# A change to a kernel

A Trainium2 kernel in raw Bass. Each change is traced through the code before it is run; then its result is given, and at the end why.

## The inputs

From the reference program:

~~~python
D_MODEL = 1024
BATCH = 1
SEQ = 1024
DEPTH = 1
DEC_BATCH = 1
DEC_SEQ = 32
PAST_LEN = 256
CHUNK = 64
N_META = 16
A_HEADS = 8
A_KV_HEADS = 2
A_GROUP = A_HEADS // A_KV_HEADS
A_HEAD_DIM = 64
A_Q = A_HEADS * A_HEAD_DIM
A_KV = A_KV_HEADS * A_HEAD_DIM
IDX_HEADS = 8
IDX_DIM = 64
IDX_Q = IDX_HEADS * IDX_DIM
TOPK_MAX = 256
Q_BLOCK = 128
B_HEADS = 4
B_KEY_DIM = 128
B_VAL_DIM = 128
B_KW = B_HEADS * B_KEY_DIM
B_WIDTH = B_HEADS * B_VAL_DIM
REC_BLOCK = 16
D_FF = 2816
ALPHA = (2.0 * DEPTH) ** 0.25
BETA = (8.0 * DEPTH) ** -0.25
LN_EPS = 1e-5
RMS_EPS = 1e-6
NEG_INF = -1e30
IN_SPLIT = (A_Q, A_KV, A_KV, IDX_Q, IDX_DIM, IDX_HEADS, B_KW, B_KW, B_WIDTH, B_WIDTH, D_MODEL, D_MODEL)
IN_TOTAL = A_Q + 2 * A_KV + IDX_Q + IDX_DIM + IDX_HEADS + 2 * B_KW + 2 * B_WIDTH + 2 * D_MODEL
kernel_name = 'hybrid_dsa_hgrn2_streaming_step'
_drawn_inputs = setup_inputs
def setup_inputs(seed: int = 0) -> dict:
    key = jax.random.key(seed)
    ks = iter(jax.random.split(key, 64))
    def nrm(shape, scale=1.0):
        return jax.random.normal(next(ks), shape, jnp.float32) * scale
    din = D_MODEL ** -0.5
    in_scales = (din, din, din * BETA, din, din, din, din, din, din * BETA, din, din, din)
    w_in = jnp.concatenate([nrm((DEPTH, D_MODEL, n), s) for n, s in zip(IN_SPLIT, in_scales)], axis=-1)
    return {
        'x_prompt': nrm((BATCH, SEQ, D_MODEL)),
        'x_sample': nrm((DEC_BATCH, DEC_SEQ, D_MODEL)),
        'cache_k': nrm((DEPTH, DEC_BATCH, PAST_LEN, A_KV_HEADS, A_HEAD_DIM)),
        'cache_v': nrm((DEPTH, DEC_BATCH, PAST_LEN, A_KV_HEADS, A_HEAD_DIM), BETA),
        'cache_kidx': nrm((DEPTH, DEC_BATCH, PAST_LEN, IDX_DIM)),
        'state_hgrn': nrm((DEPTH, DEC_BATCH, B_HEADS, B_KEY_DIM, B_VAL_DIM), 0.5),
        'meta': nrm((N_META, D_MODEL)),
        'ln1_g': 1.0 + nrm((DEPTH, D_MODEL), 0.02),
        'ln1_b': nrm((DEPTH, D_MODEL), 0.02),
        'ffn1_wg': nrm((DEPTH, D_MODEL, D_FF), din),
        'ffn1_wu': nrm((DEPTH, D_MODEL, D_FF), din),
        'ffn1_wd': nrm((DEPTH, D_FF, D_MODEL), (D_FF ** -0.5) * BETA),
        'w_in': w_in,
        'lb_param': nrm((DEPTH + 1, B_KW), 0.1),
        'g_norm': 1.0 + nrm((DEPTH, B_HEADS, B_VAL_DIM), 0.02),
        'w_a_proj': nrm((DEPTH, A_Q, D_MODEL), (A_Q ** -0.5) * BETA),
        'w_b_proj': nrm((DEPTH, B_WIDTH, D_MODEL), (B_WIDTH ** -0.5) * BETA),
        'w_out': nrm((DEPTH, D_MODEL, D_MODEL), din * BETA),
        'ln2_g': 1.0 + nrm((DEPTH, D_MODEL), 0.02),
        'ln2_b': nrm((DEPTH, D_MODEL), 0.02),
        'ffn2_wg': nrm((DEPTH, D_MODEL, D_FF), din),
        'ffn2_wu': nrm((DEPTH, D_MODEL, D_FF), din),
        'ffn2_wd': nrm((DEPTH, D_FF, D_MODEL), (D_FF ** -0.5) * BETA),
        'ln3_g': 1.0 + nrm((DEPTH, D_MODEL), 0.02),
        'ln3_b': nrm((DEPTH, D_MODEL), 0.02),
    }
def setup_inputs(seed=0):
    import zlib
    import numpy as np
    out = dict(_drawn_inputs(seed))
    spreads = {}
    factors = {'cache_k': 5.162,
     'cache_v': 3.524,
     'cache_kidx': 3.097,
     'state_hgrn': 3.796,
     'g_norm': 33.451,
     'ln2_g': 7.743,
     'ln2_b': 16.633,
     'ln3_g': 22.963,
     'ln3_b': 23.809}
    for name, (base, spread) in spreads.items():
        noise = np.random.default_rng([zlib.crc32(name.encode()), seed]).standard_normal(out[name].shape)
        drawn = base * np.exp(spread * noise) if base else spread * noise
        out[name] = __import__('jax').numpy.asarray(drawn.astype(out[name].dtype))
    for name, factor in factors.items():
        out[name] = (out[name] * factor).astype(out[name].dtype)
    return out
~~~

## The kernel

This version passes the check below. Parts that the changes do not touch are left out, as marked.

~~~python
import math
from contextlib import ExitStack
import concourse.bass as bass
from concourse import mybir
F32 = mybir.dt.float32
F32R = mybir.dt.float32r
BF16 = mybir.dt.bfloat16
I32 = mybir.dt.int32
ALU = mybir.AluOpType
ACT = mybir.ActivationFunctionType
AX = mybir.AxisListType
P = 128
D = 1024
KD = D // P
N_META, SEQ, DEC, PAST = 16, 1024, 32, 256
LP = N_META + SEQ
T = LP + DEC
# ... lines 18 to 25 left out
HEADS, DH = 8, 64
# ... lines 27 to 31 left out
BH, DK = 4, 128
RB = 80
NRB = LP // RB
# ... lines 35 to 50 left out
class Core:
    IDENT, Y, H_HI, H_LO = 0, 512, 34816, 69120
    UP_RAW, UP_HI, UP_LO, DN_RAW, DN_HI, DN_LO = 103424, 119808, 136192, 152576, 160768, 168960
    HID_HI, HID_LO, GATE, PROD, NORM, SPARE, END = 177152, 185728, 194304, 197376, 200448, 210304, 212832
    SCORE, KK, RQ, AK, AV, DIST0 = 119808, 160768, 177920, 195072, 199360, 203648
# ... lines 56 to 66 left out
    def at(self, offset, name, shape, dtype=F32):
        return self.nc.alloc_sbuf_tensor_at(name, shape, dtype, offset=BASE + offset)
    def ps(self, stack, name, shape):
        return stack.enter_context(self.nc.psum_tensor(name, shape, F32))
# ... lines 71 to 75 left out
        at = self.next
# ... lines 77 to 80 left out
    t0, n = TT[tile]
    a, b = max(t0, r0), min(t0 + n, r1)
    return (a - t0, b - a, a - r0) if b > a else None
def store_rows(eng, rows, prompt, sample, signal):
    full = LP // P
    rest = LP - full * P
    eng.dma_start(prompt[0:full * P, :].rearrange("(n p) m -> p n m", p=P), rows[:, 0:full, :]).then_inc(signal, 16)
    eng.dma_start(prompt[full * P:LP, :], rows[0:rest, full, :]).then_inc(signal, 16)
    eng.dma_start(sample, rows[rest:rest + DEC, full, :]).then_inc(signal, 16)
    return 48
class Load:
    SLOT = [0, 1, 0, 1, 0, 1, 0, 0, 0]
    BEFORE = {2: 0, 3: 1, 4: 2, 5: 3, 6: 4, 7: 6, 8: 7}
    def __init__(self, c, dram):
# ... lines 95 to 97 left out
        with ExitStack() as st:
            c.ps(st, "ld_others", [P, 4 * 512])
            self.psT = [c.ps(st, f"ld_ps{i}", [P, KD * P]) for i in (1, 0)][::-1]
# ... lines 101 to 103 left out
    def load(self, sp, t):
        for name, r0, r1 in (("meta", 0, N_META), ("x_prompt", N_META, LP), ("x_sample", LP, T)):
# ... lines 106 to 108 left out
    def identity(self, pool):
# ... lines 110 to 112 left out
        pool.affine_select(out=ident[:], in_=ident[:], compare_op=ALU.not_equal, fill=1.0, base=0,
                           pattern=[[-1, P]], channel_multiplier=1).then_inc(self.ident_ready, 1)
    def turn(self, pe, t):
        t0, n = TT[t]
        if t == 0:
            pe.wait_ge(self.ident_ready, 2)
        pe.wait_ge(self.x_in[t], 16 * sum(bool(token_rows(t, *r)) for r in ((0, N_META), (N_META, LP), (LP, T))))
# ... lines 120 to 129 left out
        t0, n = TT[t]
# ... lines 131 to 135 left out
    def rests(self, dve, t):
        dve.wait_ge(self.hi_done, t + 1)
        dve.wait_ge(self.y_done, t + 1)
        dve.tensor_tensor(self.cols(self.c.h_lo, t), self.cols(self.c.y, t), self.cols(self.c.h_hi, t).bitcast(F32),
                          ALU.subtract).then_inc(self.lo_done, 1)
class Norm:
# ... lines 142 to 157 left out
        t0, w = CHUNKS[n]
        return t[:, k0:k1, t0:t0 + w]
    def bank(self, n):
        return self.banks[n % 2][:, 0:CHUNKS[n][1]]
    def mean(self, pe, n):
# ... lines 163 to 165 left out
        for k in range(KD):
            mm = pe.matmul(self.bank(n), self.ones[:], self.cols(self.c.y, n, k, k + 1)[:, 0, :], start=k == 0, stop=k == KD - 1)
        mm.then_inc(self.mean_mm, 1)
    def variance(self, pe, n):
        pe.wait_ge(self.centred, 2 * n + 2)
        for p in range(4):
            x = 4 * n + p
            pe.wait_ge(self.sq_done, x + 1)
            for i in range(2):
                mm = pe.matmul(self.bank(n), self.ones[:], self.sq[:, x % 2, i, 0:CHUNKS[n][1]],
# ... lines 176 to 187 left out
    def deviation(self, act, n):
# ... lines 189 to 193 left out
        act.activation(self.sd[:, 0:CHUNKS[n][1]], self.bank(n), ACT.Sqrt, bias=self.eps[:]).then_inc(self.sd_done, 1)
    def heads(self, act, n):
        for q in range(2):
            act.wait_ge(self.scaled, 2 * n + q + 1)
            for k in range(4 * q, 4 * q + 4):
                y = self.cols(self.c.y, n, k, k + 1)
                act.activation(y, y, ACT.Identity, bias=self.beta[:, k:k + 1],
                               scale=self.gamma[:, k:k + 1]).then_inc(self.shifted, 1)
            act.wait_ge(self.shifted, KD * n + 4 * q + 4)
            act.activation(self.cols(self.c.h_hi, n, 4 * q, 4 * q + 4), self.cols(self.c.y, n, 4 * q, 4 * q + 4),
                           ACT.Copy).then_inc(self.hi_done, 1)
# ... lines 205 to 207 left out
    def rests(self, dve, n):
        for q in range(2):
            dve.wait_ge(self.hi_done, 2 * n + q + 1)
            dve.tensor_tensor(self.cols(self.c.h_lo, n, 4 * q, 4 * q + 4), self.cols(self.c.y, n, 4 * q, 4 * q + 4),
                              self.cols(self.c.h_hi, n, 4 * q, 4 * q + 4).bitcast(F32), ALU.subtract).then_inc(self.lo_done, 1)
    def centre(self, dve, n):
        dve.wait_ge(self.mean_mm, n + 1)
        w = CHUNKS[n][1]
        for q in range(2):
            y = self.cols(self.c.y, n, 4 * q, 4 * q + 4)
            dve.tensor_tensor(y, y, self.bank(n).unsqueeze(1).broadcast_to([P, 4, w]), ALU.subtract).then_inc(self.centred, 1)
# ... lines 219 to 228 left out
class Ffn:
# ... lines 230 to 232 left out
    def __init__(self, c, st, dram, name):
# ... lines 234 to 237 left out
        at = lambda o, n, s, d=F32: c.at(o, f"{name}_{n}", s, d)
# ... lines 239 to 241 left out
        self.up_lo = at(c.UP_LO, "up_lo", [P, 2, 2, KD, P], F32R)
# ... lines 243 to 246 left out
        ps = [c.ps(st, f"{name}_ps{'gu'[m]}{i}", [P, 512]) for i in range(3) for m in range(2)]
        self.ps_gate, self.ps_up = ps[0::2], ps[1::2]
        self.ps_dn = [c.ps(st, f"{name}_psd{i}", [P, 512]) for i in range(2)]
# ... lines 250 to 255 left out
    def load_up_first(self, sp, j):
        for i, w in enumerate((self.wg, self.wu)):
# ... lines 258 to 311 left out
    def up_half(self, pe, x, j, n, m, banks=3):
        t0, w = CHUNKS[n]
        ps = (self.ps_gate, self.ps_up)[m][x % banks]
        for k in range(KD):
            mm = product3(pe, ps[:, 0:w], self.up_hi[:, j, m, k, :], self.up_lo[:, j, m, k, :],
# ... lines 317 to 330 left out
        t0, w = CHUNKS[n]
# ... lines 332 to 356 left out
        t0, w = CHUNKS[n]
# ... lines 358 to 371 left out
        t0, w = CHUNKS[n]
# ... lines 373 to 390 left out
def front(c, block, dram, st):
# ... lines 392 to 454 left out
    def _(act):
# ... lines 456 to 478 left out
        norm.heads(act, 0)
    @block.vector
    def _(dve):
        for t in range(3):
            ld.rests(dve, t)
        f.rest_up(dve, 0, 0)
        f.rest_up(dve, 0, 1)
        for k, j, n in f.BY_CHUNK:
# ... lines 487 to 489 left out
            if k < 2:
                for t in range(3 * k + 3, 3 * k + 6):
                    ld.rests(dve, t)
# ... lines 493 to 508 left out
class LastNorm:
# ... lines 510 to 513 left out
    def __init__(self, c, dram, name):
# ... lines 515 to 524 left out
        with ExitStack() as st:
            pairs = [c.ps(st, f"{name}_psA{i}", [P, D]) for i in range(3)]
# ... lines 527 to 531 left out
    def stored(self, tile):
        R = self.ROWS
        return sum(bool(token_rows(t, *r)) for t in range(tile % R, tile + 1, R) for r in ((N_META, LP), (LP, T)))
# ... lines 535 to 537 left out
    def stores(self, sp):
        R = self.ROWS
        for t in range(self.NT):
            sp.wait_ge(self.shifted, t + 1)
            for dst, r0, r1 in ((self.dram["y_prompt"], N_META, LP), (self.dram["y_sample"], LP, T)):
# ... lines 543 to 548 left out
        t0, n = TT[t]
# ... lines 550 to 614 left out
QUERY_COLS = [(0, LP, DEC), (DEC, N_META, SEQ)]
class QueryStack:
    def __init__(self, c, name, stack, pairs):
        self.stack, self.pairs = stack, pairs
        self.hi_done, self.lo_done, self.crossed = (c.sem(f"{name}_{n}") for n in ("qhi", "qlo", "qx"))
    def parts(self, n, tile):
        for i, head in enumerate(self.pairs[n]):
            here, there = (slice(0, DH), slice(DH, P)) if i == 0 else (slice(DH, P), slice(0, DH))
            for at, t0, w in QUERY_COLS:
                yield here, there, head, slice(at, at + w), tile[here, t0:t0 + w]
    def heads(self, act, n, tile):
        for here, _, head, cols, q in self.parts(n, tile):
            act.activation(self.stack[here, head, cols], q, ACT.Copy).then_inc(self.hi_done, 1)
    def rests(self, dve, n, tile):
        for i, (here, _, head, cols, q) in enumerate(self.parts(n, tile)):
            dve.wait_ge(self.hi_done, 4 * n + i + 1)
            dve.tensor_tensor(q, q, self.stack[here, head, cols].bitcast(F32), ALU.subtract).then_inc(self.lo_done, 1)
        for i, (_, there, head, cols, q) in enumerate(self.parts(n, tile)):
            dve.wait_ge(self.lo_done, 4 * n + i + 1)
            dve.tensor_copy(self.stack[there, head, cols], q).then_inc(self.crossed, 1)
def product_stacked(pe, out, queries, k_hi, k_lo):
    pe.matmul(out, queries, k_hi, start=True, stop=False)
    return pe.matmul(out, queries, k_lo, start=False, stop=True)
class Projection:
    FIRST = 4
    def __init__(self, c, name, w, tiles, ps):
        self.c, self.w, self.tiles, self.banks = c, w.rearrange("(k p) m -> p k m", p=P), tiles, len(ps)
# ... lines 642 to 647 left out
        self.ps = ps
        self.loaded = [c.sem(f"{name}_loaded{i}") for i in range(2)]
        self.hi_done, self.lo_done, self.mm, self.drained = (
            c.sem(f"{name}_{n}") for n in ("hi_done", "lo_done", "mm", "drained"))
        F = self.FIRST
        order = [(n, i) for i in range(3) for n in range(F)] + [(n, i) for n in range(F, len(tiles)) for i in range(3)]
        self.at = {x: k for k, x in enumerate(order)}
# ... lines 655 to 657 left out
        for col, m, at in self.tiles[n]:
# ... lines 659 to 672 left out
    def multiply(self, pe, n, i):
        t0, w = CHUNKS[i]
        m = self.at[n, i]
        pe.wait_ge(self.lo_done, n + 1)
        if m >= self.banks:
            pe.wait_ge(self.drained, m - self.banks + 1)
        for k in range(KD):
            mm = product3(pe, self.ps[m % self.banks][:, 0:w], self.hi[self.buffer(n)][:, k, :], self.lo[self.buffer(n)][:, k, :],
                          self.c.h_hi[:, k, t0:t0 + w], self.c.h_lo[:, k, t0:t0 + w], k == 0, k == KD - 1)
        mm.then_inc(self.mm, 1)
    def drain(self, act, n, i, outs, func=ACT.Copy, scale=1.0):
        t0, w = CHUNKS[i]
        m = self.at[n, i]
        act.wait_ge(self.mm, m + 1)
        act.activation(outs[:, t0:t0 + w], self.ps[m % self.banks][:, 0:w], func, scale=scale).then_inc(self.drained, 1)
# ... lines 688 to 690 left out
    at, out = 0, {}
# ... lines 692 to 699 left out
PROJECTED = ([("iq", j) for j in range(4)] + [("ik", 0)] + [("f", j) for j in range(4)] + [("rq", j) for j in range(4)]
# ... lines 701 to 703 left out
COLUMN = {"iq": C_IQ, "ik": C_IK, "f": C_BF, "rq": C_BQ, "ak": C_AK, "av": C_AV, "ga": C_GA, "gb": C_GB, "bi": C_BI, "bg": C_BG}
# ... lines 705 to 718 left out
class Decay:
# ... lines 720 to 737 left out
    def per_block(self, t):
        return t[:, 0:LP].rearrange("p (n t) -> p n t", t=RB)
# ... lines 740 to 743 left out
    def constants(self, pool):
# ... lines 745 to 749 left out
        pool.memset(keep[:, LP:LP + 1], 0.0).then_inc(self.cst, 1)
        pool.affine_select(out=causal[:], in_=causal[:], compare_op=ALU.is_ge, fill=0.0, base=0,
                           pattern=[[1, RB]], channel_multiplier=-1).then_inc(self.cst, 1)
# ... lines 753 to 769 left out
        h, t0 = self.quarters[n % self.NQ]
# ... lines 771 to 781 left out
    def sums(self, dve, h):
        fx, kk, rest, d, g = self.fx, self.kk, self.rest, self.d, self.g
        b_mid, b_end, NRT = self.b_mid, self.b_end, self.NRT
        base = 7 * h
# ... lines 786 to 792 left out
        dve.wait_ge(d, base + 2)
        rows = self.per_block(fx[:, h, :])
        for out, a, b in ((b_mid, RB // 2, LP + DEC // 2), (b_end, RB - 1, T - 1)):
            dve.tensor_copy(out[:, h, 0:NRB], rows[:, :, a]).then_inc(d, 1)
            dve.tensor_copy(out[:, h, NRB:NRT], fx[:, h, b:b + 1]).then_inc(d, 1)
        dve.wait_ge(d, base + 6)
        dve.tensor_scalar(fx[:, h, LP:T], fx[:, h, LP:T], b_mid[:, h, NRB:NRT], None, ALU.subtract).then_inc(d, 1)
        dve.wait_ge(d, base + 7)
        dve.tensor_tensor(rows, rows, b_mid[:, h, 0:NRB].unsqueeze(2).broadcast_to([P, NRB, RB]),
                          ALU.subtract).then_inc(self.scanned, 1)
        if h == BH - 1:
            base = 7 * BH
            dve.tensor_tensor(g[:, :, 0:NRT], b_end[:], b_mid[:], ALU.subtract).then_inc(d, 1)
            dve.tensor_copy(g[:, :, NRT:NRT + 1], b_mid[:, :, NRB:NRT]).then_inc(d, 1)
            dve.wait_ge(d, base + 2)
            dve.tensor_tensor(g[:, :, 0:NRB - 1], g[:, :, 0:NRB - 1], b_mid[:, :, 1:NRB], ALU.add).then_inc(self.g_done, 1)
    def scale_quarter(self, dve, n):
        h, t0 = self.quarters[n % self.NQ]
# ... lines 811 to 813 left out
class Recurrence:
# ... lines 815 to 828 left out
    def span(self, m):
        return (m * RB, RB) if m < NRB else (LP, DEC)
# ... lines 831 to 840 left out
        t0, w = self.span(n)
# ... lines 842 to 847 left out
        t0, w = self.span(n)
# ... lines 849 to 853 left out
        t0, w = self.span(n)
# ... lines 855 to 861 left out
        t0, w = self.span(n)
# ... lines 863 to 869 left out
        t0, w = self.span(n)
# ... lines 871 to 885 left out
    def keep_turned(self, act, n, dst, done, turned):
        t0, w = self.span(n)
# ... lines 888 to 891 left out
        act.activation(dst[0:w, n % 2, :], self.ps_kv[0:w, :], ACT.Copy).then_inc(done, 1)
    def sample_state_grown(self, dve):
        by_head = self.by_head
        dve.wait_ge(self.st_in, 16)
        dve.memset(self.state[:, 0], 0.0).then_inc(self.zero_done, 1)
        dve.tensor_tensor(by_head(self.sample_state[:]), by_head(self.sample_state[:]),
                          self.g[:, :, self.NRT:self.NRT + 1].broadcast_to([P, BH, DK]), ALU.mult).then_inc(self.st_done, 1)
    def mask(self, dve, n):
        t0, w = self.span(n)
        dve.wait_ge(self.att_mm, n + 1)
        if n >= 2:
            dve.wait_ge(self.out_mm, n - 1)
        dst = self.att[0:w, n % 2, 0:BH * w]
        dve.tensor_scalar(dst, self.ps_ao[0:w, 0:BH * w], 1e30, -1e30, ALU.min, ALU.max).then_inc(self.bounded, 1)
        dve.wait_ge(self.bounded, n + 1)
        dve.tensor_tensor(self.by_head(dst), self.by_head(dst),
                          self.causal[0:w, 0:w].unsqueeze(1).broadcast_to([w, BH, w]), ALU.mult).then_inc(self.att_done, 1)
    def add(self, dve, n):
        by_head = self.by_head
        dve.wait_ge(self.st_mm, n + 1)
        dve.wait_ge(self.st_done, n + 1)
        if n == 0:
            dve.wait_ge(self.zero_done, 1)
        dve.tensor_tensor(self.grown_state[:], self.state[:, n % 2] if n < NRB else self.sample_state[:], self.ps_u[:],
                          ALU.add).then_inc(self.sum_done, 1)
        dve.wait_ge(self.sum_done, n + 1)
        if n >= 1:
            dve.wait_ge(self.out_mm, n)
        dve.tensor_tensor(by_head(self.state[:, 1 - n % 2]), by_head(self.grown_state[:]),
                          self.g[:, :, n:n + 1].broadcast_to([P, BH, DK]), ALU.mult).then_inc(self.st_done, 1)
    def keep_out(self, dve, n):
        t0, w = self.span(n)
        dve.wait_ge(self.out_mm, n + 1)
# ... lines 925 to 931 stand in the diff
    NI, NTL = 5, len(tiles)
    FIRST_BI = PROJECTED.index(("bi", 0))
# ... lines 934 to 939 stand in the diff
    banks = [c.ps(st, f"{n}", [P, 512]) for n in ("ixp_ps0", "ixp_ps1", "ixp_ps2", "ixp_ps3", "ix_ps0", "ix_ps1", "ix_ps2", "ix_misc")]
    pr = Projection(c, "ixp", dram["w_in"], tiles, banks[0:4])
    ps_s, ps_misc = banks[4:7], banks[7]
    low = Region(c, 139328, c.DN_RAW)
    scratch, dist = low.take("ix_scratch", [P, 2 * LP]), low.take("ix_dist", [P, LP])
    relu = scratch[:, 0:3 * 512].rearrange("p (n k) -> p n k", n=3)
    run = scratch[:, 0:LP]
    eq = scratch[:, LP:2 * LP].bitcast(BF16).rearrange("p (n k) -> p n k", n=2)
    high = Region(c, 204224, c.NORM + 9728)
    ks_t = high.take("ix_ks_t", [P, NS])
    ks_hi, ks_lo = high.take("ix_ks_hi", [P, NS], F32R), high.take("ix_ks_lo", [P, NS], F32R)
    spare = Region(c, c.SPARE, c.END)
    kidx_rows, wi = spare.take("ix_kidx_rows", [P, 2, P]), spare.take("ix_wi", [P, NB + 1, 8])
    qscale, cnt = spare.take("ix_qscale", [P, 4]), spare.take("ix_cnt", [P, NB])
    u, flip, trial, take = (spare.take(f"ix_{n}", [P, NB], I32) for n in ("u", "flip", "trial", "take"))
    bit_i, bit_f = spare.take("ix_bit_i", [P, 1], I32), spare.take("ix_bit_f", [P, 1])
    need = spare.take("ix_need", [P, NB])
    k_hi, k_lo = c.k_hi, c.k_lo
    stage = c.at(c.STAGE, "ix_stage", [P, 2, T])
    dc = c.decay = Decay(c, dram, spare)
    c.ka_hi, c.ka_lo = c.at(c.Y, "ka_hi", [P, 2, LP], F32R), c.at(c.Y + 8 * LP, "ka_lo", [P, 2, LP], F32R)
    c.k_tok, c.v_tok = c.at(c.K_TOK, "k_tok", [P, len(TT), P]), c.at(c.V_TOK, "v_tok", [P, len(TT), P])
    halves = (slice(0, DH), slice(DH, P))
    by_tokens = [(src, dst, TT[t:t + 4], t) for src, dst in ((c.ak, c.k_tok), (c.av, c.v_tok)) for t in range(0, len(TT), 4)]
    ka_hi_done, ka_lo_done, tok_mm, tok_done, tok_out = (sem(n) for n in ("kahi", "kalo", "tok_mm", "tok", "tok_out"))
    queries = QueryStack(c, "ix", c.q_stack, [(2 * j, 2 * j + 1) for j in range(4)])
    k_hi_done, k_lo_done, ks_hi_done, ks_lo_done = (sem(n) for n in ("khi", "klo", "kshi", "kslo"))
    ki_turned, ki_done, ki_out = sem("ki_turned"), sem("ki_done"), sem("ki_out")
    kidx_in, wi_turned, wi_done, kidx_mm, ks_done, k_crossed = (
        sem(n) for n in ("kidx_in", "wi_mm", "wi", "kidx_mm", "ks", "kx"))
    s_mm, relu_done, acc_done = sem("s_mm"), sem("relu"), sem("acc")
    qs_set, dist_set, d = sem("qs"), sem("dist"), sem("d")
    spilled, late_spilled = [sem(f"spilled{i}") for i in range(3)], [sem(f"late_spilled{i}") for i in range(2)]
    searched = sem("searched")
    h_out = [sem(f"h_out{i}") for i in range(3)]
    units = []
    for b in list(range(1, NB)) + ["s"]:
        for h in range(HEADS):
# ... lines 978 to 984 stand in the diff
    order = tail_order()
    blocks = [(n, b, QB) for n, b in enumerate(range(1, NB))] + [(NB - 1, "s", DEC)]
    def scores(b, rows):
        at, keys = SCORE_AT[b]
        return c.score[0:rows, at:at + keys]
    @block.sync
    def _(sp):
        norm.load(sp, dram)
        sp.wait_ge(f.up_lo_done, 2 * GROUPS)
        pr.load(sp, 0)
        pr.load(sp, 1)
        for half in range(2):
            sp.dma_start(kidx_rows[:, :, half * DH:(half + 1) * DH],
                         dram["cache_kidx"].rearrange("(n p) d -> p n d", p=P)).then_inc(kidx_in, 16)
        pr.load(sp, 2)
        pr.load(sp, 3)
        for n in range(3):
# ... lines 1002 to 1013 stand in the diff
        n_out = store_rows(sp, c.k_tok, dram["new_k_p"], dram["new_k_s"], tok_out)
        n_out += store_rows(sp, c.v_tok, dram["new_v_p"], dram["new_v_s"], tok_out)
        sp.wait_ge(tok_out, n_out)
    @block.gpsimd
    def _(pool):
        pr.split_lo(pool, 0)
# ... lines 1020 to 1027 stand in the diff
            pr.split_lo(pool, n)
    @block.tensor
    def _(pe):
        norm.ready(pe, 0)
        pe.wait_ge(f.prod_done, 6 * GROUPS)
        pr.multiply(pe, 0, 0)
        norm.variance(pe, 1)
        pr.multiply(pe, 1, 0)
        pe.wait_ge(f.y_done, 24 * GROUPS)
        norm.mean(pe, 2)
        pr.multiply(pe, 2, 0)
        pr.multiply(pe, 3, 0)
        norm.variance(pe, 2)
        for i in (1, 2):
            norm.ready(pe, i)
            for n in range(pr.FIRST):
                pr.multiply(pe, n, i)
        for n in range(pr.FIRST, NI):
            for i in range(3):
                pr.multiply(pe, n, i)
        pe.wait_ge(kidx_in, 32)
        for n in range(2):
            mm = pe.transpose(ps_misc[:, P * (n + 1):P * (n + 2)], kidx_rows[:, n, :], c.ident[:])
        mm.then_inc(kidx_mm, 1)
        pr.wait_drained(pe, NI - 1)
        for b in list(range(1, NB)) + ["s"]:
# ... lines 1054 to 1062 stand in the diff
        pe.wait_ge(k_crossed, 2)
        pe.wait_ge(ks_lo_done, 1)
        pe.wait_ge(wi_done, 2)
        pe.wait_ge(ki_done, len(TT))
        for n, (b, h, k0, w) in enumerate(units):
            if n >= 3:
                pe.wait_ge(relu_done, n - 2)
            at, hi, lo = (0, ks_hi, ks_lo) if b == "s" else (DEC + QB * b, k_hi, k_lo)
            product_stacked(pe, ps_s[n % 3][:, 0:w], c.q_stack[:, h, at:at + QB], hi[:, k0:k0 + w],
# ... lines 1072 to 1078 stand in the diff
            if what == "P":
                pr.multiply(pe, FIRST_STEP + n // 3, n % 3)
            elif what == "t":
                src, dst, tiles, t = by_tokens[n]
                if n >= 3:
                    pe.wait_ge(tok_done, n - 2)
                for i, (t0, m) in enumerate(tiles):
                    mm = pe.transpose(ps_s[n % 3][0:m, i * P:(i + 1) * P], src[:, t0:t0 + m], c.ident[:])
                mm.then_inc(tok_mm, 1)
    @block.scalar
    def _(act):
        act.wait_ge(f.up_lo_done, 2 * GROUPS)
        pr.split_hi(act, 0)
        pr.split_hi(act, 1)
        norm.squares(act, 1)
        norm.deviation(act, 1)
        act.wait_ge(f.up_mm, 6 * GROUPS)
        pr.split_hi(act, 2)
        pr.split_hi(act, 3)
        norm.heads(act, 1)
        norm.squares(act, 2)
# ... lines 1100 to 1111 stand in the diff
            if n == 4:
# ... lines 1113 to 1120 stand in the diff
            if kind == "f":
                pr.drain(act, n, i, c.y[:, j, :])
            elif kind in ("ak", "av"):
                pr.drain(act, n, i, c.ak if kind == "ak" else c.av)
            elif kind == "rq":
                pr.drain(act, n, i, c.rq[:, j, :], ACT.Silu)
            elif kind == "bi":
                if i == 0:
                    x = (j - 1) % 3
                    if j >= 1:
                        act.wait_ge(spilled[x], 16 * len(range(x, FIRST_SPILL[1] - FIRST_SPILL[0], 3)))
                pr.drain(act, n, i, c.y[:, 4 + j, :])
            else:
                late = n >= FIRST_SPILL[2]
                m = n - FIRST_SPILL[2 if late else 0]
                out = stage[:, m % 2, :] if late else c.y[:, 5 + m % 3, :]
                sent = late_spilled[m % 2] if late else spilled[m % 3]
                if i == 0:
                    if late and m == 0:
                        act.wait_ge(searched, 1)
                    if not late and m == 0:
                        act.wait_ge(ki_out, 48)
                        act.wait_ge(qs_set, 8)
                    if m >= (2 if late else 3):
                        act.wait_ge(sent, 16 * (m // (2 if late else 3)))
                if kind == "aq":
                    pr.drain(act, n, i, out, scale=qscale[:, j:j + 1])
                else:
                    pr.drain(act, n, i, out, ACT.Silu if kind == "bg" else ACT.Sigmoid)
                if i == 2:
                    pr.wait_drained(act, n)
# ... lines 1152 to 1157 stand in the diff
            act.wait_ge(s_mm, n + 1)
            if n >= 3:
                act.wait_ge(acc_done, n - 2)
# ... lines 1161 to 1167 stand in the diff
                dc.decay(act, s_mm, len(units))
        for what, n in order:
            if what == "P":
                drain(FIRST_STEP + n // 3, n % 3)
            elif what == "e":
                dc.grow_quarter(act, n)
            elif what == "G":
                dc.grow_blocks(act)
            elif what == "K":
                act.wait_ge(dc.scaled, 2 * dc.NQ)
                for g in range(2):
                    act.activation(c.ka_hi[halves[g], g, :], c.ak[halves[g], 0:LP], ACT.Copy).then_inc(ka_hi_done, 1)
        for i in range(3):
            act.wait_ge(spilled[i], 16 * len(range(i, FIRST_SPILL[1] - FIRST_SPILL[0], 3)))
        for i in range(2):
            act.wait_ge(late_spilled[i], 16 * len(range(i, NTL - FIRST_SPILL[2], 2)))
    @block.vector
    def _(dve):
        norm.rests(dve, 0)
        norm.scale(dve, 1)
        norm.centre(dve, 2)
        norm.rests(dve, 1)
# ... lines 1190 to 1196 stand in the diff
        dve.tensor_copy(ks_t[0:DH, PAST:NS], ik[:, LP:T]).then_inc(ks_done, 1)
        dve.tensor_copy(ks_t[DH:P, PAST:NS], ik[:, LP:T]).then_inc(ks_done, 1)
        dve.wait_ge(k_hi_done, 1)
        dve.tensor_tensor(k_lo[0:DH], ik, k_hi[0:DH].bitcast(F32), ALU.subtract).then_inc(k_lo_done, 1)
        dve.tensor_copy(k_hi[DH:P], k_hi[0:DH]).then_inc(k_crossed, 1)
        dve.wait_ge(k_lo_done, 1)
        dve.tensor_copy(k_lo[DH:P], k_lo[0:DH]).then_inc(k_crossed, 1)
        dve.wait_ge(ks_done, 3)
        dve.tensor_copy(ks_hi[:], ks_t[:]).then_inc(ks_hi_done, 1)
        dve.wait_ge(ks_hi_done, 1)
        dve.tensor_tensor(ks_lo[:], ks_t[:], ks_hi[:].bitcast(F32), ALU.subtract).then_inc(ks_lo_done, 1)
        dve.wait_ge(wi_turned, 1)
        scale = DH ** -0.5 * HEADS ** -0.5
        turned = ps_s[2][:].rearrange("p (b x) -> p b x", x=DH)
        dve.tensor_scalar(wi[:, 1:NB, :], turned[:, 0:NB - 1, 0:HEADS], scale, None, ALU.mult).then_inc(wi_done, 1)
# ... lines 1212 to 1218 stand in the diff
            m, col = (DEC, NB) if b == "s" else (QB, b)
            at = SCORE_AT[b][0] + k0
            acc = c.score[0:m, at:at + w]
            dve.wait_ge(relu_done, n + 1)
            if h == 0:
                dve.tensor_scalar(acc, relu[0:m, n % 3, 0:w], wi[0:m, col, 0:1], None, ALU.mult).then_inc(acc_done, 1)
            else:
                dve.wait_ge(acc_done, index[(b, h - 1, k0)] + 1)
                dve.scalar_tensor_tensor(out=acc, in0=relu[0:m, n % 3, 0:w], scalar=wi[0:m, col, h:h + 1],
                                         in1=acc, op0=ALU.mult, op1=ALU.add).then_inc(acc_done, 1)
        dve.wait_ge(acc_done, len(units))
        for b in range(1, NB):
            end = sum(SCORE_AT[b])
            dve.memset(c.score[0:64, end - 64:end], LOW).then_inc(acc_done, 1)
        for j in range(4):
            dve.memset(qscale[0:64, j:j + 1], 0.125 * 2.0 ** (j + 1)).then_inc(qs_set, 1)
            dve.memset(qscale[64:P, j:j + 1], 0.125 * 2.0 ** (j + 5)).then_inc(qs_set, 1)
        done = [0]
        def step(ins):
            done[0] += 1
            ins.then_inc(d, 1)
        def settled():
            dve.wait_ge(d, done[0])
        dc.bounds(dve)
        dve.wait_ge(dist_set, 1)
        step(dve.tensor_copy(dist[:], dist[:].bitcast(I32)))
        settled()
        step(dve.tensor_scalar(run, dist[:], -1.0, None, ALU.mult))
        settled()
        step(dve.tensor_tensor(dist[:], dist[:], run, ALU.max))
        settled()
        step(dve.tensor_scalar(dist[0:64, LP - 64:LP], dist[0:64, LP - 64:LP], FAR, None, ALU.add))
        settled()
        step(dve.tensor_copy(c.dist0[:], dist[:, LP - keys_of(0):]))
# ... lines 1253 to 1256 left out
        def count(threshold, op):
            for n, b, rows in blocks:
# ... lines 1259 to 1261 left out
                if n >= 2:
                    dve.wait_ge(d, done[0] - 1)
# ... lines 1264 to 1273 left out
        base = done[0]
        per = 3 + len(blocks) + 2
        with dve.Fori(0, 31) as r:
            at = base
# ... lines 1278 to 1295 left out
        done[0] = base + 31 * per
# ... lines 1297 to 1303 left out
        for n, b, rows in blocks:
# ... lines 1305 to 1307 left out
            z0 = LP - P - PAST if b == "s" else LP - P - N_META - QB * b
# ... lines 1309 to 1318 left out
            step(dve.scalar_tensor_tensor(out=s, in0=r_, scalar=FAR, in1=dist[0:rows, z0:z0 + keys],
# ... lines 1320 to 1324 left out
        for what, n in order:
            if what == "e":
                dc.scale_quarter(dve, n)
            elif what == "K":
                for g in range(2):
                    here, there = halves[g], halves[1 - g]
                    dve.wait_ge(ka_hi_done, g + 1)
                    dve.tensor_tensor(c.ka_lo[here, g, :], c.ak[here, 0:LP], c.ka_hi[here, g, :].bitcast(F32),
                                      ALU.subtract).then_inc(ka_lo_done, 1)
                    dve.tensor_copy(c.ka_hi[there, g, :], c.ka_hi[here, g, :])
                    dve.wait_ge(ka_lo_done, g + 1)
                    dve.tensor_copy(c.ka_lo[there, g, :], c.ka_lo[here, g, :])
            elif what == "t":
                src, dst, tiles, t = by_tokens[n]
                dve.wait_ge(tok_mm, n + 1)
                full = sum(m == P for _, m in tiles)
                if full:
                    ins = dve.tensor_copy(dst[:, t:t + full, :], ps_s[n % 3][:, 0:full * P].rearrange("p (t m) -> p t m", m=P))
                if full < len(tiles):
                    m = tiles[full][1]
                    ins = dve.tensor_copy(dst[0:m, t + full, :], ps_s[n % 3][0:m, full * P:(full + 1) * P])
                ins.then_inc(tok_done, 1)
LOOK = 2
REC_SHARE, NORM_SHARE = 0.62, 0.92
def pass_order(att_blocks, n_rec):
    units = att_blocks * HEADS
    att = [("S", n) for n in range(LOOK)]
    for n in range(units + 1):
        if n + LOOK < units:
            att.append(("S", n + LOOK))
            if (n + LOOK) % HEADS == 3 and (n + LOOK) // HEADS + 1 < att_blocks:
                att.append(("Q", (n + LOOK) // HEADS + 1))
        if n < units:
            att.append(("T", n))
        if n >= 1:
            att.append(("V", n - 1))
            if (n - 1) % HEADS == 1 and n > HEADS:
                att.append(("X", (n - 1) // HEADS - 1))
    att.append(("X", att_blocks - 1))
    rec = [("k", 0), ("v", 0), ("u", 0)]
    for m in range(n_rec):
# ... lines 1366 to 1372 stand in the diff
            out.append(rec[done])
            done += 1
        while done == len(rec) and normed < len(norm) * min(1, (i / len(att) - REC_SHARE) / (NORM_SHARE - REC_SHARE)):
            out.append(norm[normed])
            normed += 1
    return out
def act_order(order):
    out, held = [], []
    for part in order:
        if part[0] == "S" and part[1] >= LOOK:
            held.append(part)
        else:
            out.append(part)
            if part[0] == "T":
                out += held
                held = []
    return out
def mixers(c, dram):
    nc = c.nc
    NT = len(TT)
    blocks = []
    for b in [0, 1, "meta", "s"] + list(range(2, NB)):
        if b == 0:
            blocks.append((N_META, QB, keys_of(0), True, c.dist0[:]))
        elif b == "meta":
            blocks.append((0, N_META, N_META, True, c.dist0[0:N_META, N_META:2 * N_META]))
        else:
            at, keys = SCORE_AT[b]
            if b == "s":
                blocks.append((LP, DEC, keys, False, c.score[0:DEC, at:at + keys]))
            else:
                blocks.append((N_META + QB * b, QB, keys, True, c.score[:, at:at + keys]))
    units = [(b, h) for b in range(len(blocks)) for h in range(HEADS)]
    order = pass_order(len(blocks), Recurrence.NRT)
# ... lines 1407 to 1420 left out
    with ExitStack() as st:
# ... lines 1422 to 1432 left out
        halves = (slice(0, DH), slice(DH, P))
        qhi_done, qlo_done, crossed, khi_done, klo_done, k_crossed = (
            sem(n) for n in ("qhi", "qlo", "qx", "khi", "klo", "kx"))
        prob = sb("prob", [P, LOOK + 1, LP])
# ... lines 1437 to 1439 left out
        o_tok = sb("o_tok", [P, HEADS * DH])
        ps_s = [c.ps(st, f"mx_s{i}", [P, 512]) for i in range(2)]
        ps_t = [c.ps(st, f"mx_t{i}", [P, 512]) for i in range(2)]
        ps_o = c.ps(st, "mx_o", [P, 512])
# ... lines 1444 to 1450 left out
        ps_n = [c.ps(st, f"mx_n{i}", [P, 512]) for i in range(3)]
# ... lines 1452 to 1455 left out
        prep = [(c.av[:, LP:T], cv_tok[0:DEC, 2, :], DEC)]
        prep += [(ck_tok[:, n, :], ks_t[:, n * P:(n + 1) * P], P) for n in range(2)]
        Q1 = N_META + 2 * QB
        with nc.Block() as block:
            @block.sync
            def _(sp):
                r.load_state(sp)
                for part, spans in enumerate(((0, Q1), (LP, T), (Q1, LP))):
# ... lines 1464 to 1477 left out
            def _(pe):
                def cache():
                    pe.wait_ge(cache_in, 32)
                    for m, (src, dst, rows) in enumerate(prep):
# ... lines 1482 to 1484 left out
                def scores(n):
# ... lines 1486 to 1488 left out
                    if h == 0:
                        pe.wait_ge(crossed, 2 * b + 2)
                        if not prompt:
                            pe.wait_ge(k_crossed, 4)
                    for i, (k0, w) in enumerate(pieces(keys)):
# ... lines 1494 to 1498 left out
                def turn(n):
# ... lines 1500 to 1505 left out
                    for j, k in enumerate(range(0, tiles, 4)):
# ... lines 1507 to 1514 left out
                def values(n):
# ... lines 1516 to 1521 left out
                    kv = slice(DH * (h // 4), DH * (h // 4) + DH)
                    for i in range(tiles):
# ... lines 1524 to 1526 left out
                        mm = pe.matmul(ps_o[0:m, h * DH:(h + 1) * DH], prob_t[0:r, n % 2, i, 0:m], vt[0:r, i, kv],
# ... lines 1528 to 1537 left out
                for what, n in order:
# ... lines 1539 to 1558 left out
                    elif what == "n":
# ... lines 1560 to 1564 left out
                        for i, (t0, w) in enumerate(CHUNKS):
# ... lines 1566 to 1570 left out
            def _(act):
# ... lines 1572 to 1588 left out
                def keep_turned(n):
# ... lines 1590 to 1592 left out
                    for j, k in enumerate(range(0, tiles, 4)):
# ... lines 1594 to 1606 left out
                for what, n in act_order(order):
# ... lines 1608 to 1611 left out
                    elif what == "q":
                        for i, (t0, w) in enumerate(CHUNKS):
# ... lines 1614 to 1618 left out
                    elif what == "Q":
# ... lines 1620 to 1634 left out
                    elif what == "n":
                        for i, (t0, w) in enumerate(CHUNKS):
# ... lines 1637 to 1641 left out
            def _(dve):
                r.sample_state_grown(dve)
                def stack_rests(b):
# ... lines 1645 to 1650 left out
                    for g_ in range(2):
                        dve.wait_ge(qlo_done, 2 * b + g_ + 1)
                        dve.tensor_copy(stack[halves[1 - g_], b % 2, 4 * g_:4 * g_ + 4, 0:m],
                                        c.aq[halves[g_], :, q0:q0 + m]).then_inc(crossed, 1)
# ... lines 1655 to 1662 left out
                def peaks(n):
# ... lines 1664 to 1667 left out
                        dve.wait_ge(t_mm, turn_at["T", n - LOOK - 1] + ((keys_tiles(n - LOOK - 1) + 3) // 4))
                    if n >= 2:
                        dve.wait_ge(bias_done, n - 1)
                    for i, (k0, w) in enumerate(parts):
# ... lines 1672 to 1682 left out
                def outputs(b):
# ... lines 1684 to 1691 left out
                    dve.tensor_tensor(o_tok[0:m, :].rearrange("p (h d) -> p h d", h=HEADS),
                                      ps_o[0:m, :].rearrange("p (h d) -> p h d", h=HEADS),
                                      inv[0:m, :].unsqueeze(2).broadcast_to([m, HEADS, DH]), ALU.mult).then_inc(otok_done, 1)
                for what, n in order:
                    if what == "c":
                        for m, (src, dst, rows) in enumerate(prep):
                            dve.wait_ge(kv_mm, m + 1)
                            dve.tensor_copy(dst, ps_t[m % 2][0:rows, 0:P]).then_inc(kv_done, 1)
                        dve.tensor_copy(ks_t[:, PAST:NS], c.ak[:, LP:T]).then_inc(kv_done, 1)
# ... lines 1701 to 1706 left out
                    elif what == "Q":
# ... lines 1708 to 1729 left out
def back(c, block, dram, st):
# ... lines 1731 to 1733 left out
    at = lambda o, n, s, d=F32: c.at(o, f"mo_{n}", s, d)
# ... lines 1735 to 1738 left out
    up_hi, up_lo = at(c.UP_LO, "up_hi", [P, 2, KD, P], F32R), at(c.UP_LO + 8192, "up_lo", [P, 2, KD, P], F32R)
    mix_hi, mix_lo = at(c.DN_HI, "mix_hi", [P, 2, 2, CW], F32R), at(c.DN_HI + 6144, "mix_lo", [P, 2, 2, CW], F32R)
    dn_hi, dn_lo = at(177920, "dn_hi", [P, 2, KD, P], F32R), at(177920 + 8192, "dn_lo", [P, 2, KD, P], F32R)
    sig = [[at(o, f"sig{t}{g}", [P, T]) for g, o in enumerate(os)]
           for t, os in enumerate(((c.UP_HI, c.UP_HI + 4288), (c.UP_HI + 8576, c.DN_HI + 12288)))]
    pa, pb = at(c.GATE, "pa", [P, CW]), at(c.GATE + 1536, "pb", [P, CW])
    with ExitStack() as own:
        ps = [[c.ps(own, f"mo_ps{n}{i}", [P, 512]) for i in range(2)] for n in "ab"]
        ps_dn = [c.ps(own, f"mo_psd{i}", [P, 512]) for i in range(4)]
# ... lines 1748 to 1796 left out
    def _(act):
# ... lines 1798 to 1809 left out
        for n, (t0, w) in enumerate(CHUNKS):
# ... lines 1811 to 1823 left out
        norm.heads(act, 0)
# ... lines 1825 to 1831 left out
        norm.heads(act, 1)
        norm.deviation(act, 2)
        f.silu(act, 0, 1, 0, first=True)
        norm.heads(act, 2)
# ... lines 1836 to 1883 left out
    def _(pe):
        def up(i, x):
# ... lines 1886 to 1890 left out
            for g in range(2):
# ... lines 1892 to 1895 left out
                for q in range(4):
                    mm = product3(pe, ps[g][x % 2][:, 0:w], up_hi[:, j, 4 * g + q, :], up_lo[:, j, 4 * g + q, :],
# ... lines 1898 to 1965 left out
    def _(dve):
        def mix(i, x):
# ... lines 1968 to 1975 left out
            for g, dst in ((0, pa), (1, pb)):
                dve.wait_ge(up_mm, at + 1)
                dve.tensor_tensor(dst[:, 0:w], sig[j][g][:, t0:t0 + w], ps[g][x % 2][:, 0:w],
# ... lines 1979 to 2002 left out
        for n, (t0, w) in enumerate(CHUNKS):
# ... lines 2004 to 2009 left out
        for i in range(PAIRS):
# ... lines 2011 to 2021 left out
            if i == PAIRS - 1:
                norm.centre(dve, 1)
                norm.rests(dve, 0)
# ... lines 2025 to 2028 left out
        norm.rests(dve, 1)
        norm.scale(dve, 2)
        f.hidden(dve, 0, 1, 1, 0, first=True)
        norm.rests(dve, 2)
# ... lines 2033 to 2073 left out
_FLAT = {"cache_k": (PAST, P), "cache_v": (PAST, P), "cache_kidx": (PAST, DH)}
_OUTS = [("y_prompt", (SEQ, D), (1, SEQ, D)), ("y_sample", (DEC, D), (1, DEC, D)),
         ("new_k_p", (LP, P), (1, 1, LP, 2, DH)), ("new_v_p", (LP, P), (1, 1, LP, 2, DH)),
         ("new_kidx_p", (LP, DH), (1, 1, LP, DH)), ("new_state_p", (BH, DK, DK), (1, 1, BH, DK, DK)),
         ("new_k_s", (DEC, P), (1, 1, DEC, 2, DH)), ("new_v_s", (DEC, P), (1, 1, DEC, 2, DH)),
         ("new_kidx_s", (DEC, DH), (1, 1, DEC, DH)), ("new_state_s", (BH, DK, DK), (1, 1, BH, DK, DK))]
# ... lines 2080 to 2100 left out
~~~

## The check

Each version is built for the chip and then run in the instruction-level simulator with its race detector on. The run must end, and the outputs must be finite and agree with the reference within bounds. A version can fail by a data race, a semaphore race, a deadlock, NaN or inf, wrong values, a read of memory that it has not written, or a refusal by the build. The simulator fills memory that was never written with NaN and refuses most reads of bytes that still belong to an earlier tile. The race detector takes semaphore waits and drains, with what follows from them, as order. Queue order serves between TensorE's matmuls and transposes, except in the row-tile case below; on another engine it does not order a compute instruction's write after an earlier compute instruction's read, whatever the distance. It also counts as data races, when nothing orders them, two engines on one PSUM bank and 32-partition quadrant, reads included; two matmuls from different row tiles of one tiling mode into one bank and quadrant; and two Pool instructions in which different Q7 cores both read or both write the same 16 partitions, the cores being counted from each operand's start partition. A wait on an engine's compute instruction covers its earlier compute instructions. Most reads of SBUF or PSUM bytes last written under another tensor's name are refused, padding included.

## Change 1, to the kernel above

~~~diff
--- before.py
+++ after.py
@@ -925,7 +925,7 @@
         dve.tensor_copy(self.rq[:, :, t0:t0 + w], self.by_head(self.ps_ao[:, 0:BH * w])).then_inc(self.out_done, 1)
 def index_and_project(c, block, dram, st, f, norm):
     nc = c.nc
-    iq, ik, iw = c.y[:, 0:4, :], c.y[0:DH, 4, :], c.y[DH:P, 4, :]
+    ik, iw = c.y[0:DH, 4, :], c.y[DH:P, 4, :]
     ki_tok = c.y[:, 5, 0:len(TT) * DH].rearrange("p (t d) -> p t d", d=DH)
     tiles = [[(C_AQ + DH * j, DH, 0), (C_AQ + DH * (j + 4), DH, DH)] if kind == "aq" else [(COLUMN[kind] + P * j, P, 0)]
              for kind, j in PROJECTED]
@@ -934,6 +934,7 @@
     c.q_stack = c.at(c.KK, "q_stack", [P, HEADS, QCOLS], F32R)
     c.k_hi, c.k_lo = c.at(c.AK, "k_hi", [P, T], F32R), c.at(c.AV, "k_lo", [P, T], F32R)
     c.aq, c.rq = c.at(c.AQ, "aq", [P, 4, T]), c.at(c.RQ, "rq", [P, 4, T])
+    iq = [c.at(o, f"iq{j}", [P, T]) for j, o in enumerate((c.AK, c.UP_LO, c.UP_LO + 4 * T, c.UP_LO + 8 * T))]
     c.ak, c.av = c.at(c.AK, "ak", [P, T]), c.at(c.AV, "av", [P, T])
     c.score, c.dist0 = c.at(c.SCORE, "score", [P, SCORE_COLS]), c.at(c.DIST0, "dist0", [P, keys_of(0)])
     sem = lambda n: c.sem(f"ix_{n}")
@@ -978,7 +979,7 @@
             units += [(b, h, k0, w) for k0, w in pieces(SCORE_AT[b][1])]
     EARLY = 9
     gap = len(units) // EARLY
-    early = {gap * (j + 1) - 1: (NI + j // 3, j % 3) for j in range(EARLY)}
+    early = {gap * (j + 1) - 1: (NI + 1 + j // 3, j % 3) for j in range(EARLY)}
     index = {x[:3]: n for n, x in enumerate(units)}
     FIRST_SPILL = [PROJECTED.index(x) for x in (("aq", 0), ("bi", 0), ("gb", 3))]
     FIRST_STEP = NTL - STEP_TILES
@@ -1002,12 +1003,12 @@
             t0, w = CHUNKS[n]
             sp.wait_ge(norm.shifted, KD * (n + 1))
             sp.dma_start(c.y_spill[:, :, t0:t0 + w], c.y[:, :, t0:t0 + w]).then_inc(h_out[n], 16)
-        for n in range(4, NI + 3):
+        for n in range(4, NI + 4):
             pr.load(sp, n)
         sp.wait_ge(ki_done, len(TT))
         n_out = store_rows(sp, ki_tok, dram["new_kidx_p"], dram["new_kidx_s"], ki_out)
         dc.load_bounds(sp)
-        for n in range(NI + 3, NTL):
+        for n in range(NI + 4, NTL):
             pr.load(sp, n)
         sp.wait_ge(ki_out, n_out)
         sp.wait_ge(tok_done, len(by_tokens))
@@ -1020,8 +1021,10 @@
         pr.split_lo(pool, 1)
         pr.split_lo(pool, 2)
         pr.split_lo(pool, 3)
-        pool.iota(dist[:].bitcast(I32), [[-1, LP]], base=LP - P, channel_multiplier=1).then_inc(dist_set, 1)
         for n in range(4, NTL):
+            if n == NI + 2:
+                pool.wait_ge(queries.crossed, 16)
+                pool.iota(dist[:].bitcast(I32), [[-1, LP]], base=LP - P, channel_multiplier=1).then_inc(dist_set, 1)
             if n == NI + 6:
                 pool.wait_ge(s_mm, len(units))
                 dc.constants(pool)
@@ -1054,9 +1057,11 @@
             t0, m, col = (LP, DEC, NB - 1) if b == "s" else (N_META + QB * b, QB, b - 1)
             mm = pe.transpose(ps_s[2][0:m, col * DH:(col + 1) * DH], iw[:, t0:t0 + m], c.ident[DH:P, DH:P])
         mm.then_inc(wi_turned, 1)
+        for i in range(3):
+            pr.multiply(pe, NI, i)
         pe.wait_ge(ks_done, 3)
         for t, (t0, n) in enumerate(TT):
-            mm = pe.transpose((pr.ps[3] if t < 8 else ps_misc)[0:n, t % 8 * DH:(t % 8 + 1) * DH], ik[0:DH, t0:t0 + n],
+            mm = pe.transpose((pr.ps[2] if t < 8 else ps_misc)[0:n, t % 8 * DH:(t % 8 + 1) * DH], ik[0:DH, t0:t0 + n],
                               c.ident[0:DH, 0:DH])
         mm.then_inc(ki_turned, 1)
         pe.wait_ge(queries.crossed, 16)
@@ -1072,7 +1077,7 @@
                             lo[:, k0:k0 + w]).then_inc(s_mm, 1)
             if n in early:
                 pr.multiply(pe, *early[n])
-        for n in range(NI + EARLY // 3, FIRST_STEP):
+        for n in range(NI + 1 + EARLY // 3, FIRST_STEP):
             for i in range(3):
                 pr.multiply(pe, n, i)
         for what, n in order:
@@ -1100,12 +1105,12 @@
         norm.deviation(act, 2)
         norm.heads(act, 2)
         for i in range(3):
-            act.wait_ge(h_out[i], 16)
             for n in range(4):
-                pr.drain(act, n, i, iq[:, n, :])
+                pr.drain(act, n, i, iq[n])
         for n in range(NI):
             if n >= 4:
                 for i in range(3):
+                    act.wait_ge(h_out[i], 16)
                     pr.drain(act, n, i, c.y[:, 4, :])
             if n < 2:
                 pr.split_hi(act, n + 4)
@@ -1113,8 +1118,9 @@
                 pr.split_hi(act, n + 2)
             pr.wait_drained(act, n)
             if n < 4:
-                queries.heads(act, n, iq[:, n, :])
+                queries.heads(act, n, iq[n])
             else:
+                act.wait_ge(queries.crossed, 4)
                 act.activation(k_hi[0:DH], ik, ACT.Copy).then_inc(k_hi_done, 1)
         def drain(n, i):
             kind, j = PROJECTED[n]
@@ -1152,6 +1158,8 @@
                     act.dma_start(c.spill[SP[kind] + j], out).then_inc(sent, 16)
             if i == 2 and n + 2 < NTL:
                 pr.split_hi(act, n + 2)
+        for i in range(3):
+            drain(NI, i)
         act.wait_ge(queries.crossed, 16)
         for n, (b, h, k0, w) in enumerate(units):
             m = DEC if b == "s" else QB
@@ -1161,7 +1169,7 @@
             act.activation(relu[0:m, n % 3, 0:w], ps_s[n % 3][0:m, 0:w], ACT.Relu).then_inc(relu_done, 1)
             if n in early:
                 drain(*early[n])
-        for n in range(NI + EARLY // 3, FIRST_STEP):
+        for n in range(NI + 1 + EARLY // 3, FIRST_STEP):
             for i in range(3):
                 drain(n, i)
             if n == NI + 5:
@@ -1190,7 +1198,7 @@
         norm.scale(dve, 2)
         norm.rests(dve, 2)
         for n in range(4):
-            queries.rests(dve, n, iq[:, n, :])
+            queries.rests(dve, n, iq[n])
         dve.wait_ge(kidx_mm, 1)
         dve.tensor_copy(ks_t[:, 0:PAST], ps_misc[:, P:3 * P]).then_inc(ks_done, 1)
         pr.wait_drained(dve, NI - 1)
@@ -1212,7 +1220,7 @@
         dve.tensor_scalar(wi[0:DEC, NB, :], turned[0:DEC, NB - 1, 0:HEADS], scale, None, ALU.mult).then_inc(wi_done, 1)
         dve.wait_ge(ki_turned, 1)
         for t, (t0, n) in enumerate(TT):
-            bank = pr.ps[3] if t < 8 else ps_misc
+            bank = pr.ps[2] if t < 8 else ps_misc
             dve.tensor_copy(ki_tok[0:n, t, :], bank[0:n, t % 8 * DH:(t % 8 + 1) * DH]).then_inc(ki_done, 1)
         dve.wait_ge(wi_done, 2)
         for n, (b, h, k0, w) in enumerate(units):
@@ -1366,7 +1374,7 @@
         rec += [("k", m + 1), ("a", m), ("v", m + 1), ("o", m), ("u", m + 1)] if m + 1 < n_rec else [("a", m), ("o", m)]
     ahead = 8
     norm = [x for h in range(BH) for x in [("q", h), ("n", h)] + [("r", 3 * h + i) for i in range(3)] + [("g", h)]]
-    out, done, normed = [("Q", 0)] + rec[0:ahead] + [("c", 0)], ahead, 0
+    out, done, normed = rec[0:5] + [("Q", 0)] + rec[5:ahead] + [("c", 0)], ahead, 0
     for i, part in enumerate(att):
         out.append(part)
         while done < len(rec) and done - ahead < (len(rec) - ahead) * (i + 1) / (REC_SHARE * len(att)):
~~~

### Trace

1. Hunks in order.
- `iq` leaves `c.y`; `ik`, `iw` stay in plane 4.
- New tensors `iq0..iq3`, [P, T], at `c.AK`, `c.UP_LO`, +4T, +8T.
- `early` maps to tiles NI+1 onward.
- SP issues loads 4..8 before its `ki_done` wait (was 4..7), and 9 onward after it.
- Pool `iota` into `dist` moves to n == NI+2, behind `queries.crossed` 16.
- PE multiplies tile NI before the ki transposes, whose bank becomes `pr.ps[2]`; the leftover loop starts one tile later.
- ACT: `h_out` waits move to tile 4; `iq[n]` operands; a `crossed` 4 wait before `k_hi`; `drain(NI, i)` before the units; leftover loop shifted.
- DVE: `iq[n]`, bank `pr.ps[2]`.
- `pass_order`: ("Q", 0) moves behind five recurrence parts.

2. Bytes of the new tensors. T = 1072, so one is 4288 bytes. iq0 is 195072..199360, exactly up to AV. iq1 is 136192..140480, iq2 140480..144768, iq3 144768..149056. `low` starts at 139328: `ix_scratch` takes 8320 bytes to 147648, and `ix_dist` 4160 to 151808. So iq1 crosses the score area and scratch, iq2 lies in scratch, iq3 in scratch and dist. iq0 shares bytes with `k_hi`, and with GATE (194304..197376) and PROD (197376..200448). All starts are multiples of 4.

3. Can an iq drain land while the first FFN still uses GATE, PROD or up_lo? ACT reaches the drains after `norm.deviation(act, 2)` and `norm.heads(act, 2)`. Chunk 2's variance follows, on PE, `pe.wait_ge(f.y_done, 24 * GROUPS)`. All down products are then added, so every hidden part and every prod was consumed. For up_lo, ACT waited on `f.up_lo_done` and `f.up_mm` 6*GROUPS, and each drain waits `mm`, a PE instruction behind every up matmul. Closed.

4. Do the projection's own weight buffers sit under iq? Their placement (lines 642 to 647) is left out. One printed fact bears on it: the old `iota` wrote 147648..151808 right after `split_lo(3)` with no wait on any multiply, so live weights were not there. The rest of the range stays unseen and is not guessed at.

5. Readers and writers of iq. ACT drains 12 pieces, then `pr.wait_drained(act, n)` precedes `queries.heads(act, n, iq[n])`; for n = 0, at[0,2] = 8, so drained 9. DVE `rests` waits `hi_done` 4n+i+1, subtracts in place, waits `lo_done`, copies across with `crossed`. There are 4 parts per tile, so crossed reaches 4, 8, 12, 16. Columns read are 1040..1071 and 16..1039, all drained under the same name.

6. Does `k_hi` overwrite iq0 too soon? `act.wait_ge(queries.crossed, 4)` stands before the activation. The only increments come from DVE in order, so 4 means all four copies of tile 0, which follow the ACT heads and the subtractions. DVE's own `k_hi[DH:P]` write waits `k_hi_done`, behind that same wait, so DVE's earlier reads of iq0's upper half are ordered by a semaphore and not by the queue. The new wait is what closes it.

7. Does scratch, score or dist overwrite iq1..iq3 too soon? `relu` is written by ACT after `act.wait_ge(queries.crossed, 16)`. `c.score` is written by DVE after `relu_done`, hence also after it. `dist` is written by Pool after its own `crossed` 16 wait. `run` and `eq` come later on DVE. Each is written under its own name before its reads: relu per unit over `0:w`, dist whole by `iota`, `run` whole. Ordered everywhere.

8. `c.y` and the spill. The `h_out` DMAs read all planes of a chunk. Tiles 0..3 no longer write `c.y`. Tile 4 writes `c.y[:, 4, :]` chunk i after `h_out[i]`. Tile 5 is ("f", 0), drained to `c.y[:, 0, :]`, after all three waits on the same engine. `ki_tok`, plane 5, is written by DVE after `ki_turned`; PE came past `pr.wait_drained(pe, NI - 1)`, and those drains follow `h_out[2]`. Does the early drain into plane 0 destroy a query? Queries no longer live in `c.y`, so nothing of theirs is hit.

9. PSUM. Tile 4 has m = 12, 13, 14 in banks 0, 1, 2; tile 5 has 15, 16, 17 in banks 3, 0, 1, waiting drained 12, 13, 14. The ki transposes of t = 0..7 take 8*64 = 512 columns of bank 2, whose last tenant m = 14 was drained before `wait_drained(pe, NI - 1)` returned. ACT meanwhile reads 3, 0, 1 and DVE reads 2, so the Trainium skill's PSUM page, which forbids two engines in one bank and quadrant at once, is met. The next tenant of bank 2 is m = 18, tile 6 chunk 0, issued in the units after `pe.wait_ge(ki_done, len(TT))`. The old bank 3 would now collide with m = 15, and both PE and DVE were changed alike. `ps_misc` for t = 8 is behind `ks_done` 3.

10. Deadlock. PE's `multiply(NI)` needs `lo_done` 6: Pool reaches `split_lo(5)` before its new wait, fed by ACT's `split_hi(5)` at n = 1. ACT's `crossed` 4 needs only DVE rests of tile 0, fed by ACT heads at n = 0. Pool's `crossed` 16 needs heads up to n = 3; `split_lo(6)` precedes that wait. `drain(NI, 2)` issues `split_hi(7)`, needing load 7, which SP issues before its `ki_done` wait. `drain(8, 2)` of the early set splits tile 10, after SP passed `ki_done`, which DVE completes before the units. `ki_done` needs PE's transposes, which need `ks_done` from DVE after `wait_drained(NI - 1)`. No cycle appears. The wait inside `pr.load` is not printed; load 8 reusing tile 6's raw slot would need only `split_lo(6)`, free of `ki_done`.

11. Counts. Early handles tiles 6, 7, 8 (three chunks each, nine entries); leftovers run from 9 on PE and ACT alike. Tile 5 is multiplied once and drained once. `n == NI + 5` = 10 stays inside the loop, and Pool's NI+6 step is unchanged. Buffer parity: `split_hi(7)` reuses tile 5's slot after ACT saw `mm` for (5, 2), so PE has finished reading it.

12. `pass_order`. rec[0:5] is k0, v0, u0, k1, a0; then Q0; then v1, o0, u1; then c. Each part appears once, and Q0 still precedes S0, which waits `crossed`. PE, ACT and DVE derive from one list, ACT through `act_order`, which delays only the S parts from n = LOOK on, so the relative order of Q0 and the recurrence parts agrees. Does a recurrence part lean on a wait inside Q0? The Q bodies and the loads are left out; the printed recurrence code waits on its own semaphores (`att_mm`, `st_mm`, `zero_done`, `st_in`). Nothing printed ties them.

13. Weighing. No fault follows from the printed lines. The riskiest new access is `k_hi` over iq0, closed by `act.wait_ge(queries.crossed, 4)`; next come `dist` over iq3, closed by the Pool wait, and the ki bank, closed by `ki_done`. What remains open is the unseen weight placement and the unseen Q bodies. Forecast: the version should pass; if not, a data race would be the likeliest failure.

Verdict before the run: it passes the check (chance of passing: 83 in 100).

### Result

The version passed the check. It also gave the right result on a Trainium2 chip.

## Why change 1 passed

A near version failed with a data race:

~~~text
PsumBankConflict: PSUM bank conflict (core 0): PE WRITE(ixp_ps3) and the earlier Activation READ(ixp_ps3) both use PSUM bank 3, partitions 0-31, and nothing orders them: the earlier instruction is Activation instruction #202 and engine PE is only synchronized with Activation instructions through #199.
Prior Instruction I-6587 : ACT Activation wait:S[ixp_mm]>=16 out=[dt.float32@y_50_set:[[8576, 128], [1, 384]]] in=[dt.float32@ixp_ps3_set:[[512, 128], [1, 384]], 0, 1, 0] func=ActivationFunctionType.Copy  update:S[ixp_drained]++1
[cut]
~~~

From that version to this one:

~~~diff
--- before.py
+++ after.py
@@ -1062,5 +1062,5 @@
         pe.wait_ge(ks_done, 3)
         for t, (t0, n) in enumerate(TT):
-            mm = pe.transpose((pr.ps[3] if t < 8 else ps_misc)[0:n, t % 8 * DH:(t % 8 + 1) * DH], ik[0:DH, t0:t0 + n],
+            mm = pe.transpose((pr.ps[2] if t < 8 else ps_misc)[0:n, t % 8 * DH:(t % 8 + 1) * DH], ik[0:DH, t0:t0 + n],
                               c.ident[0:DH, 0:DH])
         mm.then_inc(ki_turned, 1)
@@ -1221,5 +1221,5 @@
         dve.wait_ge(ki_turned, 1)
         for t, (t0, n) in enumerate(TT):
-            bank = pr.ps[3] if t < 8 else ps_misc
+            bank = pr.ps[2] if t < 8 else ps_misc
             dve.tensor_copy(ki_tok[0:n, t, :], bank[0:n, t % 8 * DH:(t % 8 + 1) * DH]).then_inc(ki_done, 1)
         dve.wait_ge(wi_done, 2)
~~~

The easiest place to break was the bank of the key-index transposes. The change runs `pr.multiply(pe, NI, i)` just before them. Tile 5 holds m = 15, 16, 17, which is banks 3, 0 and 1 under `self.ps[m % self.banks]` with four banks. Those multiplies wait only for drained 12, 13 and 14, so none of them waits for the drain of m = 15.

The near version still transposed into `pr.ps[3]`. Its message names that drain: an Activation read of `ixp_ps3` waiting `S[ixp_mm]>=16`, which is m + 1 for m = 15. PE was synchronized with Activation only through #199, and the read is #202.

This version uses `pr.ps[2]`, in the transpose and in the copy to `ki_tok` alike. Its last tenant is m = 14, the last chunk of tile 4, covered by `pr.wait_drained(pe, NI - 1)`. Its next is m = 18, issued after `pe.wait_ge(ki_done, len(TT))`.

In the kernel before the change bank 3 was safe: its last tenant was m = 11, and tile 5 came only after `ki_done`.

The rule that two engines may not share a bank and quadrant unordered is in the check and the message. The PSUM page gives the same hazard on the chip. The near version on a chip: not run.

The trace in hindsight. Step 9 decided it: it placed m = 15 in bank 3, named the collision that the near version then showed, and closed bank 2 at both ends. Steps 4 and 10 left the weight buffers and the wait inside `pr.load` open, and step 12 the Q bodies; the pass shows no fault there in the simulator, and the chip gave the right result. Steps 5, 8 and 9 also lean on `wait_drained`, whose body is left out; the message's "through #199" fits its covering tile 4's drains, likely ending at #199.

To carry over. When a multiply is moved ahead of other PE work on a rotating set of PSUM banks, recount m modulo the bank count and check that the borrowed bank's last drain is covered by a wait already met, in both the writer and the reader of that bank.
